# A change to a kernel

A Trainium2 kernel in Tile. Each change is traced through the code before it is run; then its result is given, and at the end why.

## The inputs

From the reference program:

~~~python
D_MODEL = 2048
BATCH = 1
SEQ = 512
DEPTH = 2
EPS = 1e-6
GRID_W = 64
HEAD_DIM = 128
ATTN_HEADS = D_MODEL // 256
KV_HEADS = max(1, ATTN_HEADS // 4)
ATTN_WIDTH = ATTN_HEADS * HEAD_DIM
KV_WIDTH = KV_HEADS * HEAD_DIM
Q_BLOCK = 128
ROPE_THETA = 10000.0
ROPE_HALF = HEAD_DIM // 2
LRU_WIDTH = D_MODEL // 2
LRU_BLOCKS = 8
LRU_BLOCK = LRU_WIDTH // LRU_BLOCKS
LRU_C = 8.0
CONV_W = 4
CONV_PAD = (2, 1)
EVEN_IN = ATTN_WIDTH + 2 * KV_WIDTH + ATTN_WIDTH + 2 * LRU_WIDTH
EVEN_MIX = ATTN_WIDTH + LRU_WIDTH
MLSTM_HEADS = 8
MLSTM_V_DIM = D_MODEL // MLSTM_HEADS
MLSTM_QK_DIM = MLSTM_V_DIM // 2
MLSTM_WIDTH = MLSTM_HEADS * MLSTM_V_DIM
MLSTM_QK_WIDTH = MLSTM_HEADS * MLSTM_QK_DIM
MLSTM_CHUNK = 128
N_GATE_SETS = 4
ODD_IN = 2 * MLSTM_QK_WIDTH + 3 * MLSTM_WIDTH + N_GATE_SETS * MLSTM_HEADS
N_EVEN = (DEPTH + 1) // 2
N_ODD = DEPTH // 2
kernel_name = 'hybrid_gqa_rglru_mlstm_encoder'
~~~

The reference program's inputs, by name, type and shape:

~~~text
x: float32 [1, 512, 2048]
norm_gain: float32 [2, 2048]
final_gain: float32 [2048]
even_w_in: float32 [1, 2048, 4608]
even_w_out: float32 [1, 2048, 2048]
q_norm_gain: float32 [1, 128]
k_norm_gain: float32 [1, 128]
conv_w: float32 [1, 4, 1024]
conv_b: float32 [1, 1024]
lru_wa: float32 [1, 2, 8, 128, 128]
lru_ba: float32 [1, 2, 1024]
lru_wx: float32 [1, 2, 8, 128, 128]
lru_bx: float32 [1, 2, 1024]
lru_lambda: float32 [1, 2, 1024]
odd_w_in: float32 [1, 2048, 8224]
odd_gate_bias: float32 [1, 4, 8]
odd_norm_gain: float32 [1, 2048]
odd_w_out: float32 [1, 2048, 2048]
~~~

## The kernel

This version passes the check below. Parts that the changes do not touch are left out, as marked.

~~~python
from collections import deque
from contextlib import ExitStack
import numpy as np
import concourse.bacc as bacc
import concourse.bass as bass
import concourse.tile as tile
from concourse import mybir
from concourse.bass_utils import run_bass_kernel_spmd
F32 = mybir.dt.float32
F32R = mybir.dt.float32r
I32 = mybir.dt.int32
AF = mybir.ActivationFunctionType
ALU = mybir.AluOpType
AX = mybir.AxisListType
P = 128
S = 512
D = 2048
NT = S // P
KT = D // P
NCH = KT // 2
EPS = 1e-6
SCALE = 128 ** -0.5
NEG = -1e30
SLOT = 1032
NSLOT = 37
PB_BA, PB_BX, PB_LAM, PB_CW, PB_CB = 0, 16, 32, 48, 80
PB_G1, PB_G2, PB_GN = 88, 104, 120
PB_GF = 136
PB_COLS = 152
class Builder:
    def __init__(self, ctx, tc, a):
# ... lines 32 to 34 left out
        self.cp = ent(tc.tile_pool(name="const", bufs=1))
        self.wp = ent(tc.tile_pool(name="wts", bufs=3))
        self.wq = ent(tc.tile_pool(name="wops", bufs=4))
        self.sp = ent(tc.tile_pool(name="slots", bufs=NSLOT))
        self.hp = ent(tc.tile_pool(name="halves", bufs=8))
        self.mp = ent(tc.tile_pool(name="small", bufs=4))
        self.bank = ent(tc.tile_pool(name="bulk", bufs=4, space=mem.PSUM))
        self.aux = ent(tc.tile_pool(name="aux", bufs=4, space=mem.PSUM))
        self.dp = ent(tc.tile_pool(name="dram", bufs=1, space=mem.DRAM))
        self.lanes = [deque(), deque()]
        self.uid = 0
    def name(self, s):
        self.uid += 1
        return f"{s}{self.uid}"
    def slot(self, s, dt=F32):
        return self.sp.tile([P, SLOT], dt, tag="slot", name=self.name(s))
    def slot2(self, s, dt=F32):
        return self.slot(s, dt)[:, 0:1024].rearrange("p (a b) -> p a b", a=2)
    def half(self, s, dt=F32):
        return self.hp.tile([P, 512], dt, tag="half", name=self.name(s))
    def psum(self, s, dt=F32):
        return self.aux.tile([P, 512], dt, tag="aux", name=self.name(s))
    def small(self, n, s, bufs=4):
        return self.mp.tile([P, n], F32, tag=f"sm_{s}", name=self.name(s), bufs=bufs)
    def const(self, shape, s, dt=F32):
        return self.cp.tile(shape, dt, tag=s, name=s)
    def add(self, lane, gen):
        self.lanes[lane].append(gen)
    def pump(self, lane, n=1):
        q = self.lanes[lane]
        while n > 0 and q:
            try:
                next(q[0])
                n -= 1
            except StopIteration:
                q.popleft()
    def drain_until(self, lane, cond):
        while not cond():
            assert self.lanes[lane], "nothing left to wait for"
            self.pump(lane)
    def rsqrt(self, dst, src, n):
        v = self.nc.vector
        b, c = self.small(n, f"rsb{n}", 2), self.small(n, f"rsc{n}", 2)
        v.tensor_scalar(out=b.bitcast(I32), in0=src.bitcast(I32), scalar1=1, scalar2=None,
                        op0=ALU.arith_shift_right)
        v.tensor_scalar(out=b.bitcast(I32), in0=b.bitcast(I32), scalar1=-1.0,
                        scalar2=float(0x5F3759DF), op0=ALU.mult, op1=ALU.add)
        for it in range(3):
            v.tensor_mul(c, b, b)
            v.scalar_tensor_tensor(out=c, in0=c, scalar=-0.5, in1=src, op0=ALU.mult, op1=ALU.mult)
            o = dst if it == 2 else b
            v.scalar_tensor_tensor(out=o, in0=c, scalar=1.5, in1=b, op0=ALU.add, op1=ALU.mult)
    def mean_rsqrt(self, dst, ssq, width, n):
        ms = self.small(n, f"ms{n}", 2)
        self.nc.vector.tensor_scalar(out=ms, in0=ssq, scalar1=1.0 / width, scalar2=EPS,
                                     op0=ALU.mult, op1=ALU.add)
        self.rsqrt(dst, ms, n)
        return ms
    def log1p_exp_neg_abs(self, x, n):
# ... lines 94 to 107 left out
        return q
    def split(self, h, l, x):
        self.nc.scalar.copy(h, x)
        self.nc.vector.tensor_sub(l, x, h.bitcast(F32))
    def mm(self, out, a, b, start, stop):
        self.nc.tensor.matmul(out, a, b, start=start, stop=stop)
    def tr(self, out, x, ident):
        self.nc.tensor.transpose(out, x, ident)
    def tr_split(self, oh, ol, xh, xl, view=None):
        for src, dst, eng in ((xh, oh, self.nc.scalar.copy), (xl, ol, self.nc.vector.tensor_copy)):
            ps = self.psum("tr", F32R)
            for i in range(4):
                c = slice(i * P, (i + 1) * P)
                self.tr(ps[:, c], src[:, c], self.identr)
            ps = ps.bitcast(F32)
            eng(dst, ps if view is None else view(ps))
    def mm3(self, out, ah, al, bh, bl, start=True, stop=True):
        self.mm(out, ah, bh, start=start, stop=False)
        self.mm(out, ah, bl, start=False, stop=False)
        self.mm(out, al, bh, start=False, stop=stop)
    def load_consts(self):
        nc, a = self.nc, self.a
        self.ident = self.const([P, P], "ident")
        self.identr = self.const([P, P], "identr", F32R)
        self.pb = self.const([P, PB_COLS], "pb")
        nc.scalar.dma_start(out=self.pb, in_=a["params"])
        nc.scalar.dma_start(out=self.ident, in_=a["ident"])
        nc.vector.tensor_copy(self.identr, self.ident)
        self.ones = self.const([P, P], "ones")
        nc.gpsimd.memset(self.ones, 1.0)
        self.rcol = self.const([P, NT], "rcol")
        self.rB = self.const([P, S], "rB")
        self.r2 = self.const([P, NT], "r2")
        self.r2s = self.const([P, NT], "r2s")
        self.ms2 = self.const([P, NT], "ms2")
        self.lamc = self.const([P, 16], "lamc")
        self.lamn = self.const([P, 16], "lamn")
        self.masks = self.const([P, 2, P], "masks")
        nc.scalar.dma_start(out=self.masks, in_=a["masks"].rearrange("m p f -> p m f"))
        self.gbias = self.const([P, 32], "gbias")
        nc.scalar.dma_start(out=self.gbias, in_=a["gate_bias"].partition_broadcast(P))
    def w_chunk(self, g, c):
        ap = g["w"]
        return ap[2 * c * P:(2 * c + 2) * P, :].rearrange("(j p) f -> p j f", p=P)
    def emit_load(self, i):
# ... lines 153 to 157 left out
        raw = self.wp.tile([P, 2, 512], F32, tag="raw", name=self.name("raw"))
        if g["lay"] == "W7":
# ... lines 160 to 165 left out
            return
        self.nc.sync.dma_start(out=raw, in_=self.w_chunk(g, c))
        self.raw[i] = raw
    def emit_split(self, i):
        if i >= len(self.steps):
            return
        g, c = self.steps[i]
        if g.get("pre"):
            g["pre"](c)
        raw = self.raw.pop(i)
        if g["lay"] == "W7":
            self.wsp[i] = self.w7_ops(*raw)
            return
        if g.get("resident") and c < 5:
            wh, wl = self.slot2("rwh", F32R), self.slot2("rwl", F32R)
        else:
            wh = self.wq.tile([P, 2, 512], F32R, tag="wh", name=self.name("wh"))
            wl = self.wq.tile([P, 2, 512], F32R, tag="wl", name=self.name("wl"))
        self.split(wh, wl, raw)
        self.wsp[i] = (wh, wl)
    def bulk_mm(self, g, ps, xs, ws, b, c):
        (xh, xl), (wh, wl) = xs, ws
        f = slice(b * P, (b + 1) * P)
        for j in range(2):
            st = c == 0 and j == 0
            sp = c == NCH - 1 and j == 1
            if g["lay"] == "T":
                self.mm3(ps, wh[:, j, f], wl[:, j, f], xh[:, j, :], xl[:, j, :], st, sp)
            else:
                self.mm3(ps, xh[:, j, f], xl[:, j, f], wh[:, j, :], wl[:, j, :], st, sp)
    def ahead(self, i, loads, splits):
        while self.nload <= i + loads:
            self.emit_load(self.nload)
            self.nload += 1
        while self.nsplit <= i + splits:
            self.emit_split(self.nsplit)
            self.nsplit += 1
    def run_steps(self, groups):
        self.steps = [(g, c) for g in groups for c in range(NCH)]
        self.raw, self.wsp = {}, {}
        self.nload = self.nsplit = 0
        self.ahead(0, 2, 1)
        i = 0
        for g in groups:
            if g["lay"] == "W7":
                self.run_w7(g, i)
                i += NCH
                continue
            g["ps"] = [None] * 4
            if g.get("resident"):
                self.run_last(g, i)
                i += NCH
                continue
            for c in range(NCH):
                self.ahead(i, 3, 2)
                ws = self.wsp.pop(i)
                for b in range(4):
                    if c == 0:
                        g["ps"][b] = self.bank.tile([P, 512], F32, tag="bulk", name=self.name("bk"))
                    self.bulk_mm(g, g["ps"][b], g["x"](c), ws, b, c)
                    if c < NCH - 1 and b == 1:
                        self.pump(0)
                if c == NCH - 1:
                    for b in range(4):
                        g["evac"](b, g["ps"][b])
                    if g.get("after"):
                        g["after"]()
                    self.pump(0)
                self.pump(1)
                i += 1
    W7 = ((0, "B", 0, 0, 0), (5, "T", 1, 0, 1), (2, "B", 1, 1, 0), (6, "T", 2, 1, 1),
          (7, "B", 3, 2, 1), (4, "T", 0, 2, 0), (3, "T", 3, 3, 0))
    def w7_sums(self, raw):
        po = self.nc.gpsimd
        s = self.slot("w7s")[:, 0:1024].rearrange("p (c q f) -> p c q f", c=2, q=4)
        r = raw.rearrange("p (c j) (h f) -> p c j h f", c=2, h=2)
        a11, a21, a12, a22 = (r[:, :, j, h, :] for j in range(2) for h in range(2))
        for q, x, y, op in ((0, a21, a22, ALU.add), (2, a11, a21, ALU.subtract),
                            (1, s[:, :, 0, :], a11, ALU.subtract), (3, a12, s[:, :, 1, :], ALU.subtract)):
            po.tensor_tensor(out=s[:, :, q, :], in0=x, in1=y, op=op)
        return s
    def w7_ops(self, raw, s):
        wh = self.wq.tile([P, 8, P], F32R, tag="wh", name=self.name("wh"))
        wl = self.wq.tile([P, 8, P], F32R, tag="wl", name=self.name("wl"))
        self.split(wh[:, 0:4, :], wl[:, 0:4, :], raw.rearrange("p j (h f) -> p (j h) f", h=2))
        self.split(wh[:, 4:8, :], wl[:, 4:8, :], s)
        return wh, wl
    def x7_ops(self, raw, first):
        po = self.nc.gpsimd
        x = raw.rearrange("p j (t s) -> p t j s", t=2)
        bh, bl, th, tl, ts = (self.slot(n, dt)[:, 0:1024].rearrange("p (q s) -> p q s", q=4) for n, dt in
                              (("bh", F32R), ("bl", F32R), ("th", F32R), ("tl", F32R), ("ts", F32)))
        po.tensor_tensor(out=ts[:, 0, :], in0=x[:, 1, 0, :], in1=x[:, 0, 0, :], op=ALU.subtract)
        po.tensor_tensor(out=ts[:, 2, :], in0=x[:, 1, 1, :], in1=x[:, 1, 0, :], op=ALU.subtract)
        po.tensor_tensor(out=ts[:, 1, :], in0=x[:, 1, 1, :], in1=ts[:, 0, :], op=ALU.subtract)
        po.tensor_tensor(out=ts[:, 3, :], in0=x[:, 0, 1, :], in1=ts[:, 1, :], op=ALU.subtract)
        b4 = [b.rearrange("p (t j) s -> p t j s", t=2) for b in (bh, bl)]
        if first:
            po.memset(bh[:, 2, :].bitcast(F32), 0.0)
            self.split(b4[0][:, 0], b4[1][:, 0], x[:, 0])
            self.split(bh[:, 3, :], bl[:, 3, :], x[:, 1, 1, :])
        else:
            self.split(b4[0], b4[1], x)
        self.split(th, tl, ts)
        return {"B": (bh, bl), "T": (th, tl)}
    def run_w7(self, g, i):
        pool, tag = (self.bank, "bulk") if g["f"] % 2 == 0 else (self.aux, "aux")
        ps = [None] * 4
        def product(n, c):
            a, kind, q, b, hf = self.W7[n]
            wh, wl = self.wsp[i + c]
            xh, xl = g["x"](c)[kind]
            out = ps[b][:, hf * 256:hf * 256 + 256]
            last = c == NCH - 1 and (b == 3 or n % 2 == 1)
            if c == 0 and b < 3 and n % 2 == 0:
                z = (xh[:, 0:4:2, :], xh[:, 1:3, :], xh[:, 2:4, :])[b]
                self.mm(ps[b].rearrange("p (h s) -> p h s", h=2), wh[:, a, :], z, start=True, stop=False)
            else:
                self.mm(out, wh[:, a, :], xh[:, q, :], start=c == 0 and b == 3, stop=False)
            self.mm(out, wh[:, a, :], xl[:, q, :], start=False, stop=False)
            self.mm(out, wl[:, a, :], xh[:, q, :], start=False, stop=last)
        for c in range(NCH):
            self.ahead(i + c, 4, 3)
            if c == 0:
                ps = [pool.tile([P, 512], F32, tag=tag, name=self.name("s7")) for _ in range(4)]
            for n in range(7):
                product(n, c)
                if c == NCH - 1 and (n % 2 or n == 6):
                    self.w7_evac(g, n // 2, ps[n // 2])
            self.wsp.pop(i + c)
            self.pump(0)
            self.pump(1)
        if g.get("after"):
            g["after"]()
    def w7_evac(self, g, b, ps):
        v, po = self.nc.vector, self.nc.gpsimd
        x = self.xres[g["f"]].rearrange("p f (t s) -> p (f t) s", t=2)
        p2 = ps.rearrange("p (h s) -> p h s", h=2)
        if b == 0:
# ... lines 305 to 313 left out
        elif b == 2:
            v.tensor_add(x[:, 1:4:2, :], x[:, 1:4:2, :], p2[:, 0:1, :].to_broadcast([P, 2, 256]))
            v.tensor_add(x[:, 1, :], x[:, 1, :], p2[:, 1, :])
        else:
            v.tensor_add(x[:, 2, :], x[:, 2, :], p2[:, 0, :])
            g["evac"]()
class Layer1(Builder):
    def x_load(self, src):
        def f(c):
            t = self.slot2("xr")
            self.nc.sync.dma_start(
                out=t, in_=src[2 * c * P:(2 * c + 2) * P, :].rearrange("(j p) s -> p j s", p=P))
            self.xraw[c] = t
        return f
    def x_split(self, c, lst, goff):
        nc = self.nc
        raw = self.xraw.pop(c)
        h, l = self.slot2("xh", F32R), self.slot2("xl", F32R)
        for j in range(2):
            k = 2 * c + j
            gcol = self.pb[:, goff + k:goff + k + 1]
            nc.scalar.activation(h[:, j, :], raw[:, j, :], AF.Copy, scale=gcol)
            nc.vector.scalar_tensor_tensor(out=l[:, j, :], in0=raw[:, j, :], scalar=gcol,
                                           in1=h[:, j, :].bitcast(F32), op0=ALU.mult, op1=ALU.subtract)
        lst.append((h, l))
        for j in range(2):
            self.square_acc(raw[:, j, :], raw[:, j, :], c == 0 and j == 0)
    def square_acc(self, sq, x, first):
        self.nc.scalar.activation(sq, x, AF.Square)
        if first:
            self.acc = self.half("acc")
            self.nc.gpsimd.tensor_copy(self.acc, sq)
        else:
            self.nc.gpsimd.tensor_tensor(out=self.acc, in0=self.acc, in1=sq, op=ALU.add)
    def row_rsqrt(self, dst, tiles):
        n = len(tiles)
        pc = self.psum("stc")
        for i, tt in enumerate(tiles):
            self.mm(pc[:, 2 * i:2 * i + 2], self.acc[:, tt * P:(tt + 1) * P], self.ones[:, 0:2],
                    start=True, stop=True)
        s = self.small(n, "rowss", 2)
        self.nc.vector.tensor_copy(s, pc[:, 0:2 * n:2])
        return self.mean_rsqrt(dst, s, D, n)
    def stats_gen(self):
        nc = self.nc
        self.row_rsqrt(self.rcol, range(NT))
        scr = self.dp.tile([NT, P], F32, tag="rscr", name="rscr")
        nc.sync.dma_start(out=scr.rearrange("t p -> p t"), in_=self.rcol)
        nc.sync.dma_start(out=self.rB.rearrange("p (t q) -> p t q", t=NT), in_=scr.partition_broadcast(P))
        yield
        self.rope_tables()
        yield
    def stats2_gen(self):
        v = self.nc.vector
        ms = self.row_rsqrt(self.r2, range(NT))
        v.tensor_mul(self.ms2, ms, self.r2)
        v.tensor_scalar(out=self.r2s, in0=self.r2, scalar1=SCALE, scalar2=None, op0=ALU.mult)
        yield
    def lam_prep(self):
        nc = self.nc
        lam = self.pb[:, PB_LAM:PB_LAM + 16]
        lp = self.log1p_exp_neg_abs(lam, 16)
        m = self.small(16, "lam_m", 1)
        nc.vector.tensor_scalar(out=m, in0=lam, scalar1=-1.0, scalar2=0.0, op0=ALU.mult, op1=ALU.max)
        nc.vector.tensor_add(m, m, lp)
        nc.vector.tensor_scalar(out=self.lamc, in0=m, scalar1=8.0, scalar2=None, op0=ALU.mult)
        nc.vector.tensor_scalar(out=self.lamn, in0=m, scalar1=-8.0, scalar2=None, op0=ALU.mult)
    def rope_tables(self):
        nc, a = self.nc, self.a
        cs = self.slot2("ropecs")
# ... lines 384 to 412 left out
    def tile_sumsq(self, dst, x, nh):
        nc = self.nc
        sq = self.half("sqt")[:, 0:nh * P]
        nc.scalar.activation(sq, x, AF.Square)
        nc.vector.tensor_reduce(out=dst, in_=sq.rearrange("p (h d) -> p h d", h=nh), op=ALU.add, axis=AX.X)
    def kv_evac(self, tt, ps):
        nc = self.nc
        if tt == 0:
            self.vh = self.slot("vh", F32R)[:, 0:1024].rearrange("p (t f) -> p t f", t=NT)
            self.vl = self.slot("vl", F32R)[:, 0:1024].rearrange("p (t f) -> p t f", t=NT)
            self.kraw = self.slot("kraw")[:, 0:1024].rearrange("p (t f) -> p t f", t=NT)
        r = self.rcol[:, tt:tt + 1]
        nc.scalar.activation(self.kraw[:, tt, :], ps[:, 0:256], AF.Copy, scale=r)
        nc.scalar.activation(self.vh[:, tt, :], ps[:, 256:512], AF.Copy, scale=r)
        nc.vector.scalar_tensor_tensor(out=self.vl[:, tt, :], in0=ps[:, 256:512], scalar=r,
                                       in1=self.vh[:, tt, :].bitcast(F32), op0=ALU.mult, op1=ALU.subtract)
# ... lines 429 to 456 left out
    def q_evac(self, g):
        def f(tt, ps):
            if tt == 0:
                self.qraw[g] = [None] * NT
            if tt % 2 == 0:
                s = self.slot2("qraw")
                self.qraw[g][tt], self.qraw[g][tt + 1] = s[:, 0, :], s[:, 1, :]
            self.nc.scalar.activation(self.qraw[g][tt], ps, AF.Copy, scale=self.rcol[:, tt:tt + 1])
        return f
# ... lines 466 to 540 left out
        def f(b, ps):
            nc = self.nc
            i = base + b // 2
            if b % 2 == 0:
                self.gate[i] = self.slot2("gate")
            gt = self.gate[i][:, b % 2, :]
            nc.vector.tensor_mul(gt, ps, self.rB)
            nc.scalar.activation(gt, gt, AF.Silu)
            if b % 2:
                self.gate_done.add(i)
                self.try_mix(i)
        return f
    def value_ready(self, i):
        self.value_done.add(i)
        if i not in self.gate_done:
            d = self.dp.tile([P, 2, S], F32, tag=f"mixd{i}", name=f"mixd{i}")
            self.nc.sync.dma_start(out=d, in_=self.mixv.pop(i))
            self.mixd[i] = d
        self.try_mix(i)
    def try_mix(self, i):
        if i in self.gate_done and i in self.value_done:
            if i in self.mixd:
                self.mixv[i] = self.slot2("mixr")
                self.nc.sync.dma_start(out=self.mixv[i], in_=self.mixd[i])
            self.nc.vector.tensor_mul(self.mixv[i], self.mixv[i], self.gate.pop(i))
            self.mixed.add(i)
    def xlru_evac(self, g):
        def f(b, ps):
            nc = self.nc
            i = 2 * g + b // 2
            if b % 2 == 0:
                self.xpad[i] = self.slot("xpad").rearrange("p (j s) -> p j s", j=2)
                nc.gpsimd.memset(self.xpad[i][:, :, 0:2], 0.0)
                nc.gpsimd.memset(self.xpad[i][:, :, 514:516], 0.0)
            nc.vector.tensor_mul(self.xpad[i][:, b % 2, 2:514], ps, self.rB)
        return f
    def lru_gen(self, i):
        nc, pb, v = self.nc, self.pb, self.nc.vector
        xp = self.xpad[i]
        xc = self.slot2("xc")
        hl, wh, wl = [None] * 2, [None] * 2, [None] * 2
        rr, ii = [None] * 2, [None] * 2
        def conv(j):
            b = 2 * i + j
            w = self.half("lwr")
            nc.sync.dma_start(out=w, in_=self.a["lru_w"][b])
            nc.scalar.activation(xc[:, j, :], xp[:, j, 0:512], AF.Identity,
                                 bias=pb[:, PB_CB + b:PB_CB + b + 1],
                                 scale=pb[:, PB_CW + 4 * b:PB_CW + 4 * b + 1])
            for t in range(1, 4):
                v.scalar_tensor_tensor(out=xc[:, j, :], in0=xp[:, j, t:t + 512],
                                       scalar=pb[:, PB_CW + 4 * b + t:PB_CW + 4 * b + t + 1],
                                       in1=xc[:, j, :], op0=ALU.mult, op1=ALU.add)
            hl[j] = self.slot2("xchl", F32R)
            self.split(hl[j][:, 0, :], hl[j][:, 1, :], xc[:, j, :])
            ws = self.slot2("lws", F32R)
            self.split(ws[:, 0, :], ws[:, 1, :], w)
            wh[j], wl[j] = ws[:, 0, :], ws[:, 1, :]
        def gates(j, d):
            b = 2 * i + j
            if d == 0:
                rr[j], ii[j] = self.slot2("lr"), self.slot2("li")
            for gi, (dst, off) in enumerate(((rr, PB_BA), (ii, PB_BX))):
                ps = self.psum("lg")
                ws = slice((2 * gi + d) * P, (2 * gi + d + 1) * P)
                self.mm3(ps, wh[j][:, ws], wl[j][:, ws], hl[j][:, 0, :], hl[j][:, 1, :])
                col = off + 2 * b + d
                v.tensor_scalar(out=dst[j][:, d, :], in0=ps, scalar1=pb[:, col:col + 1], scalar2=None, op0=ALU.add)
        conv(0)
        yield
# ... lines 611 to 626 left out
        for j in range(2):
            for d in range(2):
                nc.gpsimd.tensor_tensor(out=ii[j][:, d, :], in0=ii[j][:, d, :], in1=xc[:, j, :], op=ALU.mult)
        yield
        for j in range(2):
# ... lines 632 to 634 left out
            for d in range(2):
                e2 = self.half("le2")
                nc.gpsimd.tensor_tensor(out=e2, in0=rr[j][:, d, :], in1=rr[j][:, d, :], op=ALU.mult)
                v.scalar_tensor_tensor(out=tau[j][:, d, :], in0=e2, scalar=1.0, in1=tau[j][:, d, :],
                                       op0=ALU.add, op1=ALU.mult)
        yield
        yield
        for j in range(2):
            nc.scalar.activation(tau[j], tau[j], AF.Sqrt)
            nc.gpsimd.tensor_tensor(out=ii[j], in0=ii[j], in1=tau[j], op=ALU.mult)
        yield
        yield
        y = self.slot2("y")
        for j in range(2):
            v.tensor_tensor_scan(out=tau[j][:, 0, :], data0=rr[j][:, 0, :], data1=ii[j][:, 0, :],
                                 initial=0.0, op0=ALU.mult, op1=ALU.add)
            v.tensor_tensor_scan(out=tau[j][:, 1, ::-1], data0=rr[j][:, 1, ::-1], data1=ii[j][:, 1, ::-1],
                                 initial=0.0, op0=ALU.mult, op1=ALU.add)
            nc.gpsimd.tensor_tensor(out=y[:, j, :], in0=tau[j][:, 0, :], in1=tau[j][:, 1, :], op=ALU.add)
        self.mixv[4 + i] = y
        self.value_ready(4 + i)
        yield
    def mix_split(self, c):
        for ln in (0, 1):
            if c not in self.mixed:
                self.drain_until(ln, lambda: c in self.mixed or not self.lanes[ln])
        assert c in self.mixed
        self.ms.append(self.x7_ops(self.mixv.pop(c), not self.ms))
    def res_pre(self, f, src, first=None):
        def pre(c):
            if first:
                first(c)
            if c == 2:
                t = self.slot2("xres")
                self.nc.sync.dma_start(
                    out=t, in_=src[2 * f * P:(2 * f + 2) * P, :].rearrange("(j p) s -> p j s", p=P))
                self.xres[f] = t
        return pre
    def out_pre(self, fg, first, src):
        def f(c):
            if fg == 0:
                first(c)
            if c == 4:
                for i in (2 * fg, 2 * fg + 1):
                    t = self.slot2("xres")
                    self.nc.sync.dma_start(
                        out=t, in_=src[2 * i * P:(2 * i + 2) * P, :].rearrange("(j p) s -> p j s", p=P))
                    self.xres[i] = t
        return f
    def out1_evac(self, f):
        def evac():
            self.nc.sync.dma_start(
                out=self.x2d[2 * f * P:(2 * f + 2) * P, :].rearrange("(j p) s -> p j s", p=P),
                in_=self.xres.pop(f))
        return evac
class Layer2(Layer1):
    def gates_load(self):
        nc = self.nc
        raw = self.half("wgr").rearrange("p (k f) -> p k f", k=KT)
        nc.sync.dma_start(out=raw, in_=self.a["odd_w_in"][:, 8192:8224].rearrange("(k p) f -> p k f", p=P))
        self.wg = []
        for i in range(2):
            w = self.slot("wg", F32R)[:, 0:1024].rearrange("p (k f) -> p k f", k=8)
            nc.gpsimd.memset(w[:, :, 64:128].bitcast(F32), 0.0)
            self.split(w[:, :, 0:32], w[:, :, 32:64], raw[:, 8 * i:8 * i + 8, :])
            self.wg.append(w)
    def gates_gen(self):
        nc, v = self.nc, self.nc.vector
        ps = self.psum("gt")
        for k in range(KT):
            xh, xl = self.x2s[k // 2]
            self.mm(ps, self.wg[k // 8][:, k % 8, :], xh[:, k % 2, :], start=k == 0, stop=False)
            self.mm(ps, self.wg[k // 8][:, k % 8, :], xl[:, k % 2, :], start=False, stop=k == KT - 1)
            if k % 4 == 3:
                yield
# ... lines 710 to 712 left out
        ps = self.psum("gt")
        for tt in range(NT):
            self.tr(ps[:, tt * 64:(tt + 1) * 64], gt[0:64, tt * P:(tt + 1) * P], self.ident[0:64, 0:64])
        raw = self.half("gtr")[:, 0:256].rearrange("p (t f) -> p t f", t=NT)
# ... lines 717 to 727 left out
        pad = self.half("gpad")
        nc.gpsimd.memset(pad, 0.0)
        il = pad[:, 0:512].rearrange("p (w t f) -> p w t f", w=2, t=NT)
        for d in range(2):
# ... lines 732 to 735 left out
        for w in range(2):
            pt = self.psum("gT")
            for tt in range(NT):
                self.tr(pt[0:64, tt * P:(tt + 1) * P], il[:, w, tt, :], self.ident)
            rows.append(pt)
        fm = self.slot2("gfm")
        am = self.slot2("gam")
        oz = self.slot2("goz")
        nc.gpsimd.memset(fm[0:64], 0.0)
        nc.gpsimd.memset(oz[0:64, 0, :], 1.0)
        nc.gpsimd.memset(oz[0:64, 1, :], 0.0)
        F, M, a, em = fm[0:64, 0, :], fm[0:64, 1, :], am[0:64, 0, :], am[0:64, 1, :]
        lf = rows[1]
# ... lines 749 to 758 left out
        nc.scalar.activation(em, em, AF.Exp, scale=-1.0)
        v.tensor_scalar(out=F, in0=M, scalar1=-1.0, scalar2=None, op0=ALU.mult)
        self.negm = self.dp.tile([16, S], F32, tag="negm", name="negm")
        nc.sync.dma_start(out=self.negm[0:8, :], in_=F[0:8])
        nc.sync.dma_start(out=self.negm[8:16, :], in_=F[32:40])
        yield
        cols = []
        for w in range(2):
            pt = self.psum("gC")
            for tt in range(NT):
                self.tr(pt[:, tt * 64:(tt + 1) * 64], am[0:64, w, tt * P:(tt + 1) * P],
                                    self.ident[0:64, 0:64])
            cols.append(pt)
        self.acol = self.const([P, NT, 40], "acol")
        self.ecol = self.const([P, NT, 40], "ecol")
        nc.scalar.copy(self.acol, cols[0][:, 0:256].rearrange("p (t f) -> p t f", t=NT)[:, :, 0:40])
        for tt in range(NT):
            v.tensor_scalar(out=self.ecol[:, tt, :], in0=cols[1][:, tt * 64:tt * 64 + 40],
                            scalar1=self.ms2[:, tt:tt + 1], scalar2=None, op0=ALU.mult)
        yield
    def qk_evac(self, p):
        def f(b, ps):
            t = self.slot2("qk", F32R)
            self.split(t[:, 0, :], t[:, 1, :], ps)
            self.qk[p, b] = t
        return f
    def v_evac(self, p):
        def f(tt, ps):
            nc = self.nc
            t = self.slot("vv", F32R).rearrange("p (w h d) -> p w h d", w=2, h=2)
            r = self.r2[:, tt:tt + 1]
            v2 = ps.rearrange("p (h d) -> p h d", h=2)
            nc.scalar.activation(t[:, 0, :, 0:256], v2, AF.Copy, scale=r)
            nc.vector.scalar_tensor_tensor(out=t[:, 1, :, 0:256], in0=v2, scalar=r,
                                           in1=t[:, 0, :, 0:256].bitcast(F32), op0=ALU.mult, op1=ALU.subtract)
            nc.gpsimd.memset(t[:, 0, :, 256:258].bitcast(F32), 1.0)
            nc.gpsimd.memset(t[:, 1, :, 256:258].bitcast(F32), 0.0)
            self.v2[p, tt] = t
        return f
    def o_evac(self, p):
        def f(tt, ps):
            nc = self.nc
            if tt == 0:
                self.need_h(p)
                self.ssqh[p] = self.small(8, "ssqh", 2)
            hb = self.hfb[p][tt // 2][:, tt % 2, :]
            s = self.half("sig")
            nc.scalar.activation(s, ps, AF.Sigmoid, scale=self.r2[:, tt:tt + 1])
            nc.vector.tensor_mul(hb, hb, s)
            for h in range(2):
                hs = slice(h * 256, (h + 1) * 256)
                nc.scalar.activation(s[:, hs], hb[:, hs], AF.Square,
                                     accum_out=self.ssqh[p][:, 2 * tt + h:2 * tt + h + 1])
            if tt == NT - 1:
                self.rh[p] = self.small(8, "rh", 2)
                self.mean_rsqrt(self.rh[p], self.ssqh[p], 256, 8)
        return f
    def z_evac(self, p):
        def f(tt, ps):
            nc = self.nc
            hb = self.hfb[p][tt // 2][:, tt % 2, :]
            s = self.half("slz")
            nc.scalar.activation(s, ps, AF.Silu, scale=self.r2[:, tt:tt + 1])
            for h in range(2):
                hs = slice(h * 256, (h + 1) * 256)
                nc.vector.scalar_tensor_tensor(out=hb[:, hs], in0=hb[:, hs],
                                               scalar=self.rh[p][:, 2 * tt + h:2 * tt + h + 1],
                                               in1=s[:, hs], op0=ALU.mult, op1=ALU.mult)
        return f
    def hT_gen(self, p):
        nc = self.nc
        hb = self.hfb.pop(p)
        for j in range(4):
            k = 4 * p + j
# ... lines 833 to 836 left out
            if j % 2 == 0:
                t = self.slot2("hT")
            nc.scalar.activation(t[:, j % 2, :], ps, AF.Copy, scale=self.pb[:, PB_GN + k:PB_GN + k + 1])
            if j % 2:
                yield
                nc.sync.dma_start(out=self.hTd[(k - 1) * P:(k + 1) * P, :].rearrange("(j p) s -> p j s", p=P),
                                  in_=t)
                self.hT_stored.add(k // 2)
    def need_h(self, p):
        if p not in self.h_done:
            self.drain_until(0, lambda: p in self.h_done)
    def head_gen(self, p, e):
        nc, v = self.nc, self.nc.vector
        h = 2 * p + e
        q, k = self.qk.pop((p, e)), self.qk.pop((p, 2 + e))
        nm, dg = self.slot2("nm"), self.slot2("dg")
        nc.sync.dma_start(out=nm, in_=self.negm[h:16:8, :].partition_broadcast(P))
        for d in range(2):
            nc.gpsimd.tensor_tensor(out=dg[:, d, :].rearrange("p (b t) -> p b t", b=NT),
                                    in0=nm[:, d, :].rearrange("p (b t) -> p b t", b=NT),
                                    in1=self.masks[:, d, :].unsqueeze(1).to_broadcast([P, NT, P]), op=ALU.add)
# ... lines 858 to 865 left out
        for j in range(NT):
            lo, hi = j * P, (j + 1) * P
            ps = self.psum("ST")
            js = slice(lo, hi)
            self.mm3(ps, k[:, 0, js], k[:, 1, js], q[:, 0, :], q[:, 1, :])
            dd = self.slot("dd")
            nf, nb = 512 - lo, hi
# ... lines 873 to 883 left out
            v.scalar_tensor_tensor(out=dd[:, nf:nf + nb], in0=ps[:, 0:hi], scalar=rs, in1=dd[:, nf:nf + nb],
                                   op0=ALU.mult, op1=ALU.mult)
            self.split(wf[j][0], wf[j][1], dd[:, 0:nf])
            self.split(wb[j][0], wb[j][1], dd[:, nf:nf + nb])
            yield
        if e == 0:
            self.hfb[p] = [self.slot2("hfb") for _ in range(2)]
        for i in range(NT):
            pf, pk = self.psum("nf"), self.psum("nb")
            for j in range(i + 1):
                vv = self.v2[p, j]
                c = slice((i - j) * P, (i - j + 1) * P)
                self.mm3(pf[:, 0:258], wf[j][0][:, c], wf[j][1][:, c], vv[:, 0, e, :], vv[:, 1, e, :],
                         j == 0, j == i)
            for j in range(i, NT):
                vv = self.v2[p, j]
                c = slice(i * P, (i + 1) * P)
                self.mm3(pk[:, 0:258], wb[j][0][:, c], wb[j][1][:, c], vv[:, 0, e, :], vv[:, 1, e, :],
                         j == i, j == NT - 1)
            st = self.small(4, "den", 4)
            for d, ps in enumerate((pf, pk)):
                v.tensor_scalar(out=st[:, d:d + 1], in0=ps[:, 256:257], scalar1=-1.0, scalar2=None, op0=ALU.mult)
                v.scalar_tensor_tensor(out=st[:, d:d + 1], in0=ps[:, 256:257], scalar=st[:, d:d + 1],
                                       in1=self.ecol[:, i, 32 * d + h:32 * d + h + 1], op0=ALU.max, op1=ALU.max)
            v.reciprocal(st[:, 2:4], st[:, 0:2])
            hb = self.hfb[p][i // 2][:, i % 2, e * 256:(e + 1) * 256]
            nc.scalar.activation(hb, pf[:, 0:256], AF.Copy, scale=st[:, 2:3])
            v.scalar_tensor_tensor(out=hb, in0=pk[:, 0:256], scalar=st[:, 3:4], in1=hb, op0=ALU.mult, op1=ALU.add)
            yield
        if e == 1:
            self.h_done.add(p)
            for j in range(NT):
                self.v2.pop((p, j))
    def h_split(self, c):
        for ln in (0, 1):
            if c not in self.hT_stored:
                self.drain_until(ln, lambda: c in self.hT_stored or not self.lanes[ln])
        raw = self.slot2("hTr")
        self.nc.sync.dma_start(out=raw, in_=self.hTd[2 * c * P:(2 * c + 2) * P, :]
                               .rearrange("(j p) s -> p j s", p=P))
        h, l = self.slot2("hh", F32R), self.slot2("hl", F32R)
        self.split(h, l, raw)
        self.hs.append((h, l))
    def out2_evac(self, fg):
        def f(b, ps):
            i = 2 * fg + b // 2
            self.out2_add(4 * fg + b, slice(0, S), ps)
            for j in range(2):
                k = 2 * i + j
                if b % 2:
                    self.nc.gpsimd.tensor_scalar(out=self.xres[i][:, j, :], in0=self.xres[i][:, j, :],
                                                 scalar1=self.pb[:, PB_GF + k:PB_GF + k + 1], scalar2=1.0,
                                                 op0=ALU.mult, op1=ALU.mult)
        return f
    def out2_add(self, k, cs, ps):
        x3 = self.xres[k // 2][:, k % 2, cs]
        self.nc.vector.tensor_add(x3, x3, ps)
        sq = self.half("sq3")[:, cs]
        self.nc.scalar.activation(sq, x3, AF.Square)
        if k == 0:
            self.acc = self.half("acc3")
            self.nc.gpsimd.tensor_copy(self.acc[:, cs], sq)
        else:
            eng = self.nc.vector if k >= 12 else self.nc.gpsimd
            eng.tensor_tensor(out=self.acc[:, cs], in0=self.acc[:, cs], in1=sq, op=ALU.add)
    def run_last(self, g, i0):
        nc = self.nc
        for c in range(2, NCH):
            self.ahead(i0 + c, 1, 0)
        for hf in range(2):
            cs = slice(hf * 256, (hf + 1) * 256)
            for b in range(4):
                ps = self.bank.tile([P, 512], F32, tag="bulk", name=self.name("bk"))
                f = slice(b * P, (b + 1) * P)
                for c in range(NCH):
                    (xh, xl), (wh, wl) = g["x"](c), self.wsp[i0 + c]
                    for j in range(2):
                        self.mm3(ps[:, 0:256], wh[:, j, f], wl[:, j, f], xh[:, j, cs], xl[:, j, cs],
                                 c == 0 and j == 0, c == NCH - 1 and j == 1)
                    if c % 4 == 3:
                        self.pump(0)
                self.out2_add(12 + b, cs, ps[:, 0:256])
            r = self.small(2, "r3", 2)
            self.row_rsqrt(r, (2 * hf, 2 * hf + 1))
            dg = self.half("diag")[:, 0:256]
            for i in range(2):
                nc.vector.tensor_scalar(out=dg[:, i * P:(i + 1) * P], in0=self.ident, scalar1=r[:, i:i + 1],
                                        scalar2=None, op0=ALU.mult)
            pr = self.psum("rB")
            self.mm(pr[:, 0:256], self.ones, dg, start=True, stop=True)
            rb = self.half("rb3")[:, 0:256]
            nc.scalar.copy(rb, pr[:, 0:256])
            for i in (6, 7, 0, 1, 2, 3, 4, 5):
                for j in range(2):
                    k = 2 * i + j
                    x3 = self.xres[i][:, j, cs]
                    if k >= 12:
                        nc.vector.scalar_tensor_tensor(out=x3, in0=x3, scalar=self.pb[:, PB_GF + k:PB_GF + k + 1],
                                                       in1=rb, op0=ALU.mult, op1=ALU.mult)
                    else:
                        eng = nc.gpsimd if j and i % 2 else nc.vector
                        eng.tensor_tensor(out=x3, in0=x3, in1=rb, op=ALU.mult)
                (nc.sync if i % 2 else nc.scalar).dma_start(
                    out=self.a["out"][2 * i * P:(2 * i + 2) * P, cs].rearrange("(j p) s -> p j s", p=P),
                    in_=self.xres[i][:, :, cs])
    def build(self):
        a = self.a
        self.qraw, self.qT, self.xpad, self.gate, self.mixv, self.mixd = {}, {}, {}, {}, {}, {}
        self.gate_done, self.value_done, self.mixed = set(), set(), set()
        self.xres, self.xraw, self.x1s, self.x2s, self.ms, self.hs = {}, {}, [], [], [], []
        self.qk, self.v2, self.hfb, self.ssqh, self.rh = {}, {}, {}, {}, {}
        self.h_done, self.hT_stored = set(), set()
        self.rq = [self.const([P, 16], f"rq{g}") for g in range(2)]
        self.x2d = self.dp.tile([D, S], F32, tag="x2d", name="x2d")
        self.hTd = self.dp.tile([D, S], F32, tag="hTd", name="hTd")
        self.load_consts()
        w1, wo1, w2, wo2 = a["even_w_in"], a["even_w_out"], a["odd_w_in"], a["odd_w_out"]
        def grp(w, lo, lay, x, evac, **kw):
            return dict(w=w[:, lo:lo + 512], lay=lay, x=x, evac=evac, **kw)
        def kv_pre(c):
            self.x_split(c, self.x1s, PB_G1)
            if c == 4:
                self.lam_prep()
            if c == NCH - 1:
                add(0, self.stats_gen())
        def qk_pre(c):
            self.x_split(c, self.x2s, PB_G2)
            if c == NCH - 1:
                add(0, self.stats2_gen())
                add(0, self.gates_gen())
        x1, x2 = self.x1s.__getitem__, self.x2s.__getitem__
        mx, hx = self.ms.__getitem__, self.hs.__getitem__
        add = self.add
        groups = [grp(w1, 1024, "tok", x1, self.kv_evac, pre=kv_pre, ld=self.x_load(a["xT"]),
                      after=lambda: add(0, self.k_gen()))]
        def after_q(g):
            def f():
                add(0, self.q_gen(g))
                add(0, self.attn_gen(g))
            return f
        def after_lru(g):
            def f():
                add(1, self.lru_gen(2 * g))
                add(1, self.lru_gen(2 * g + 1))
            return f
        L = [grp(w1, 2560 + 512 * g, "T", x1, self.xlru_evac(g), after=after_lru(g)) for g in range(2)]
        Q = [grp(w1, 512 * g, "tok", x1, self.q_evac(g), after=after_q(g)) for g in range(2)]
        GA = [grp(w1, 1536 + 512 * g, "T", x1, self.gate_evac(2 * g)) for g in range(2)]
        GL = [grp(w1, 3584 + 512 * g, "T", x1, self.gate_evac(4 + 2 * g)) for g in range(2)]
        groups += [Q[0], L[0], L[1], Q[1], GL[0], GL[1], GA[0], GA[1]]
        order = [0, 1, 4, 5, 6, 7, 2, 3]
        built = iter(order)
        def mix_next():
            self.mix_split(next(built))
        def early(c):
            if c >= 2:
                mix_next()
        def late(c):
            if c >= 6:
                mix_next()
        groups[-1]["pre"] = early
        groups += [dict(w=wo1[:, 256 * f:256 * f + 256], lay="W7", f=f, order=order, x=mx, evac=self.out1_evac(f),
                        pre=self.res_pre(f, a["xT"], None if f else late)) for f in range(8)]
        groups[-3]["after"] = self.gates_load
        def qkw(p):
            g = grp(w2, 0, "T", x2, self.qk_evac(p))
            g["wqk"] = (256 * p, 1024 + 256 * p)
            if p == 0:
                g["pre"], g["ld"] = qk_pre, self.x_load(self.x2d)
            return g
        def after_v(p):
            def f():
                add(0, self.head_gen(p, 0))
                add(0, self.head_gen(p, 1))
            return f
        QK = [qkw(p) for p in range(4)]
        V = [grp(w2, 2048 + 512 * p, "tok", x2, self.v_evac(p), after=after_v(p)) for p in range(4)]
        O = [grp(w2, 4096 + 512 * p, "tok", x2, self.o_evac(p)) for p in range(4)]
        Z = [grp(w2, 6144 + 512 * p, "tok", x2, self.z_evac(p), after=lambda p=p: add(1, self.hT_gen(p)))
             for p in range(4)]
        groups += [QK[0], V[0], QK[1], V[1], O[0], Z[0], QK[2], V[2], O[1], Z[1], QK[3], V[3],
                   O[2], Z[2], O[3], Z[3]]
        groups += [grp(wo2, 512 * f, "T", hx, self.out2_evac(f), pre=self.out_pre(f, self.h_split, self.x2d),
                       resident=f == 3) for f in range(4)]
        self.run_steps(groups)
    def w_chunk(self, g, c):
        if "wqk" in g:
            lo = g["wqk"]
            w = self.a["odd_w_in"][2 * c * P:(2 * c + 2) * P, :]
            return [w[:, l:l + 256].rearrange("(j p) f -> p j f", p=P) for l in lo]
        return super().w_chunk(g, c)
    def emit_load(self, i):
        if i < len(self.steps) and "wqk" in self.steps[i][0]:
            g, c = self.steps[i]
            if g.get("ld"):
                g["ld"](c)
            raw = self.wp.tile([P, 2, 512], F32, tag="raw", name=self.name("raw"))
            for j, ap in enumerate(self.w_chunk(g, c)):
                self.nc.sync.dma_start(out=raw[:, :, 256 * j:256 * j + 256], in_=ap)
            self.raw[i] = raw
        else:
            super().emit_load(i)
_INS = ("xT", "params", "ident", "masks", "gate_bias", "rope_c", "rope_s", "qk_gain", "lru_w",
        "even_w_in", "even_w_out", "odd_w_in", "odd_w_out")
def _build(arrays):
    nc = bacc.Bacc("TRN2", target_bir_lowering=False, num_devices=1,
                   dynamic_dma_scratch_size=1024)
    a = {n: nc.dram_tensor(f"in_{n}_dram", arrays[n].shape, F32, kind="ExternalInput").ap() for n in _INS}
    a["out"] = nc.dram_tensor("out_dram", (D, S), F32, kind="ExternalOutput").ap()
    with tile.TileContext(nc) as tc:
        with ExitStack() as ctx:
            b = Layer2(ctx, tc, a)
            b.build()
    return nc
def _rope_tables():
    t = np.arange(S)
    half = 64
    inv = np.float32(10000.0) ** (-np.arange(0, half, 2, dtype=np.float32) / np.float32(half))
    row = (t // 64).astype(np.float32)[:, None] * inv
    col = (t % 64).astype(np.float32)[:, None] * inv
    c = np.concatenate([np.cos(row), np.cos(row), np.cos(col), np.cos(col)], axis=1)
    s = np.concatenate([-np.sin(row), np.sin(row), -np.sin(col), np.sin(col)], axis=1)
    return np.ascontiguousarray(c, np.float32), np.ascontiguousarray(s, np.float32)
def _swap(g):
    return g.reshape(2, 2, 32)[:, ::-1].reshape(128)
def kernel(**inputs):
    i = {k: np.asarray(v) for k, v in inputs.items()}
    x = i["x"][0]
    def cols(v):
        return v.reshape(-1, P).T
    def cols2(v):
        return v.reshape(2, 8, P).transpose(2, 1, 0).reshape(P, 16)
# ... lines 1116 to 1120 left out
    s = np.arange(P)
    masks = np.stack([np.where(s[:, None] <= s[None, :], 0.0, NEG),
                      np.where(s[:, None] >= s[None, :], 0.0, NEG)]).astype(np.float32)
    rc, rs = _rope_tables()
    gq, gk = i["q_norm_gain"][0], i["k_norm_gain"][0]
# ... lines 1126 to 1145 left out
~~~

## The check

Each version is built for the chip and then run in the instruction-level simulator with its race detector on. The run must end, and the outputs must be finite and agree with the reference within bounds. A version can fail by a data race, a semaphore race, a deadlock, NaN or inf, wrong values, a read of memory that it has not written, or a refusal by the build. The simulator fills memory that was never written with NaN and refuses most reads of bytes that still belong to an earlier tile. Tile gives a tile its slot at its first write; tiles of one tag take their slots in the order in which the code first writes them, while other ready work may be reordered; a deadlock over slots is found when the kernel is built.

## Change 1, to the kernel above

~~~diff
--- before.py
+++ after.py
@@ -269,7 +269,7 @@
         self.split(th, tl, ts)
         return {"B": (bh, bl), "T": (th, tl)}
     def run_w7(self, g, i):
-        pool, tag = (self.bank, "bulk") if g["f"] % 2 == 0 else (self.aux, "aux")
+        pool, tag = (self.bank, "bulk") if (g["f"] + g.get("flip", 0)) % 2 == 0 else (self.aux, "aux")
         ps = [None] * 4
         def product(n, c):
             a, kind, q, b, hf = self.W7[n]
@@ -670,10 +670,8 @@
                     out=t, in_=src[2 * f * P:(2 * f + 2) * P, :].rearrange("(j p) s -> p j s", p=P))
                 self.xres[f] = t
         return pre
-    def out_pre(self, fg, first, src):
+    def out_pre(self, fg, src):
         def f(c):
-            if fg == 0:
-                first(c)
             if c == 4:
                 for i in (2 * fg, 2 * fg + 1):
                     t = self.slot2("xres")
@@ -921,23 +919,35 @@
         raw = self.slot2("hTr")
         self.nc.sync.dma_start(out=raw, in_=self.hTd[2 * c * P:(2 * c + 2) * P, :]
                                .rearrange("(j p) s -> p j s", p=P))
-        h, l = self.slot2("hh", F32R), self.slot2("hl", F32R)
-        self.split(h, l, raw)
-        self.hs.append((h, l))
-    def out2_evac(self, fg):
-        def f(b, ps):
-            i = 2 * fg + b // 2
-            self.out2_add(4 * fg + b, slice(0, S), ps)
+        first = not self.hs
+        self.hs.append(self.x7_ops(raw, first))
+        if first:
+            self.b12 = self.b12_split(raw)
+    def b12_split(self, raw):
+        b = self.const([P, 2, 256], "b12", F32R)
+        self.split(b[:, 0, :], b[:, 1, :], raw[:, 0, 256:512])
+        return b[:, 0, :], b[:, 1, :]
+    def h_op(self, c, j, hf):
+        if c == 0 and j == 0 and hf == 1:
+            return self.b12
+        return tuple(t[:, 2 * hf + j, :] for t in self.hs[c]["B"])
+    def out2_evac(self, f):
+        def evac():
+            x = self.xres[f]
             for j in range(2):
-                k = 2 * i + j
-                if b % 2:
-                    self.nc.gpsimd.tensor_scalar(out=self.xres[i][:, j, :], in0=self.xres[i][:, j, :],
-                                                 scalar1=self.pb[:, PB_GF + k:PB_GF + k + 1], scalar2=1.0,
-                                                 op0=ALU.mult, op1=ALU.mult)
-        return f
+                k = 2 * f + j
+                self.out2_square(k, slice(0, S))
+                self.nc.gpsimd.tensor_scalar(out=x[:, j, :], in0=x[:, j, :], scalar2=1.0, op0=ALU.mult,
+                                             scalar1=self.pb[:, PB_GF + k:PB_GF + k + 1], op1=ALU.mult)
+            self.nc.sync.dma_start(out=self.x3d[2 * f * P:(2 * f + 2) * P, :].rearrange("(j p) s -> p j s", p=P),
+                                   in_=self.xres.pop(f))
+        return evac
     def out2_add(self, k, cs, ps):
         x3 = self.xres[k // 2][:, k % 2, cs]
         self.nc.vector.tensor_add(x3, x3, ps)
+        self.out2_square(k, cs)
+    def out2_square(self, k, cs):
+        x3 = self.xres[k // 2][:, k % 2, cs]
         sq = self.half("sq3")[:, cs]
         self.nc.scalar.activation(sq, x3, AF.Square)
         if k == 0:
@@ -948,7 +958,13 @@
             eng.tensor_tensor(out=self.acc[:, cs], in0=self.acc[:, cs], in1=sq, op=ALU.add)
     def run_last(self, g, i0):
         nc = self.nc
-        for c in range(2, NCH):
+        for c in self.hs:
+            c.pop("T")
+        for i in range(6):
+            self.xres[i] = self.slot2("xres")
+            nc.scalar.dma_start(out=self.xres[i], in_=self.x3d[2 * i * P:(2 * i + 2) * P, :]
+                                .rearrange("(j p) s -> p j s", p=P))
+        for c in range(NCH):
             self.ahead(i0 + c, 1, 0)
         for hf in range(2):
             cs = slice(hf * 256, (hf + 1) * 256)
@@ -956,9 +972,10 @@
                 ps = self.bank.tile([P, 512], F32, tag="bulk", name=self.name("bk"))
                 f = slice(b * P, (b + 1) * P)
                 for c in range(NCH):
-                    (xh, xl), (wh, wl) = g["x"](c), self.wsp[i0 + c]
+                    wh, wl = self.wsp[i0 + c]
                     for j in range(2):
-                        self.mm3(ps[:, 0:256], wh[:, j, f], wl[:, j, f], xh[:, j, cs], xl[:, j, cs],
+                        xh, xl = g["x"](c, j, hf)
+                        self.mm3(ps[:, 0:256], wh[:, j, f], wl[:, j, f], xh, xl,
                                  c == 0 and j == 0, c == NCH - 1 and j == 1)
                     if c % 4 == 3:
                         self.pump(0)
@@ -996,6 +1013,7 @@
         self.rq = [self.const([P, 16], f"rq{g}") for g in range(2)]
         self.x2d = self.dp.tile([D, S], F32, tag="x2d", name="x2d")
         self.hTd = self.dp.tile([D, S], F32, tag="hTd", name="hTd")
+        self.x3d = self.dp.tile([D, S], F32, tag="x3d", name="x3d")
         self.load_consts()
         w1, wo1, w2, wo2 = a["even_w_in"], a["even_w_out"], a["odd_w_in"], a["odd_w_out"]
         def grp(w, lo, lay, x, evac, **kw):
@@ -1063,8 +1081,20 @@
              for p in range(4)]
         groups += [QK[0], V[0], QK[1], V[1], O[0], Z[0], QK[2], V[2], O[1], Z[1], QK[3], V[3],
                    O[2], Z[2], O[3], Z[3]]
-        groups += [grp(wo2, 512 * f, "T", hx, self.out2_evac(f), pre=self.out_pre(f, self.h_split, self.x2d),
-                       resident=f == 3) for f in range(4)]
+        h_built = iter(range(NCH))
+        def h_next():
+            self.h_split(next(h_built))
+        def early2(c):
+            if c >= 2:
+                h_next()
+        def late2(c):
+            if c >= 6:
+                h_next()
+        groups[-1]["pre"] = early2
+        groups += [dict(w=wo2[:, 256 * f:256 * f + 256], lay="W7", f=f, order=range(NCH), x=hx,
+                        flip=1, evac=self.out2_evac(f), pre=self.res_pre(f, self.x2d, None if f else late2))
+                   for f in range(6)]
+        groups.append(grp(wo2, 1536, "T", self.h_op, None, resident=True, pre=self.out_pre(3, self.x2d)))
         self.run_steps(groups)
     def w_chunk(self, g, c):
         if "wqk" in g:
~~~

### Trace

1. The hunks, in order.
 - `run_w7`: the PSUM pool parity becomes `g["f"] + g.get("flip", 0)`, choosing tag "bulk" or tag "aux" (4 buffers each).
 - `out_pre`: loses `first`.
 - `h_split`: calls `x7_ops` (slots bh, bl, th, tl, ts) instead of making two slots, plus `b12_split` on the first call.
 - `b12_split`, `h_op`: new const tile "b12" [P, 2, 256], and an accessor over `hs[c]["B"]`.
 - `out2_evac`: per-f; squares, scales, stores xres to DRAM `x3d`. `out2_square` is factored out.
 - `run_last`: pops "T", reloads xres 0..5 from x3d, runs `ahead` from c = 0, reads operands by `g["x"](c, j, hf)`.
 - `build`: x3d; `early2` as pre of Z[3]; six W7 groups f = 0..5 with `flip=1`, `late2` as first of f = 0; one resident group at column 1536.

2. Indices of the output features. Six W7 groups of 256 columns cover 0..1535, which is xres 0..5, k = 0..11. The resident group covers 1536..2047, k = 12..15, matching `self.out2_add(12 + b, cs, ...)` and `out_pre(3, ...)`, which loads xres 6 and 7. The gain for k < 12 is applied in `out2_evac` after the square, and `run_last` multiplies those by `rb` only. These agree.

3. Is the zeroed quarter of chunk 0 handled? `x7_ops` with first True does `po.memset(bh[:, 2, :]...)` and never writes bl[:, 2, :]. The q index is 2t + j. The W7 products take "B" with q 0, 1, 3; z at b = 0 takes xh[0] and xh[2], and xh[2] is zero. `h_op(0, 0, 1)` would be index 2, and it returns `self.b12` instead, written from `raw[:, 0, 256:512]`, which is j = 0, tokens 256..511. No unwritten byte is read, and the value is right.

4. New operands. `x7_ops` runs on GpSimd over SBUF only; the b12 split is ScalarE then VectorE on SBUF. The x3d round trip is through a DRAM tile that Tile tracks, and the stores precede the loads in code. `self.xres.pop(f)` follows both `out2_square` calls, which read `self.xres[f]`. Legal.

5. SBUF space, in bytes per partition. Slots 37 × 4128 = 152736; raw 3 × 4096 = 12288; wh and wl 8 × 4096 = 32768; halves 16384; sum 214176. The printed consts total about 7008, and b12 adds 2048: 223232. Against 224 KiB = 229376 less the 1024 scratch (about 228,200), about 5,000 remain for the small pool. Its printed tags at widths 2, 4, 8, 16 take roughly 1.3 KiB; some tags lie in left-out lines, so the total cannot be closed exactly, but nothing printed exceeds it.

6. Slots. `early2` runs h_split(0..5) while Z[3] frees x2s[c] pair by pair. At h_split(5): x2s[5..7] 6, hs 20, new 6, hfb(3) 2, total 34. At h_split(7), emitted at f = 0, c = 4: hs 28, xres 1, w7s 2 (f0 c = 7 and f1 c = 0), new 6, total 37. That equals NSLOT, and raw(6) and ts(6) are released by their own splits. In the last W7 group, rwh/rwl of resident chunk 0 are written from step c = 5, when T of chunks 0..4 has had its last reader. In `run_last`: B 16, xres 8, rw 10, total 34. The slot tag has no cycle.

7. PSUM now. For f = 0 the parity is (0 + 1) % 2 = 1, so `pool, tag` is `(self.aux, "aux")`. Four s7 tiles take all 4 aux buffers. Their first writes are the c = 0 products (every b appears: `W7` has b = 0, 0, 1, 1, 2, 2, 3). Their last readers are the `w7_evac` calls, guarded by `if c == NCH - 1 and ...`. So aux is fully held from c = 0 until c = 7 of f = 0. Who else writes an aux tile in that span, and does c = 7 depend on it?

8. The span's dependencies. The product at c = 6 reads hs[6], and at c = 7 hs[7]. hs[7] comes from `h_split(7)`, whose raw load reads hTd rows 14·P..16·P. Those rows are stored by `hT_gen(3)` at j = 3: k = 15, `self.hT_stored.add(k // 2)` = 7. `hT_gen(3)` is added only by `after` of Z[3], at its c = 7.

9. When its pieces are emitted. At Z[3], c = 7: `after()` adds the generator, `pump(0)` has nothing, then `self.pump(1)` runs it once. hT_gen(2) was already drained to the end, because h_split(5) needed its k = 11 store and the generator then falls off its loop. So this pump takes hT_gen(3) through j = 0 and j = 1 to the first `yield`. Two transposed tiles are now ahead of the s7 tiles in code.
 Next, `run_w7` for f = 0: `self.ahead(i + c, 4, 3)` at c = 0 makes splits up to c = 3. `late2` does nothing below 6, so nothing drains the lane. The four s7 tiles are made and written by the seven products. Only then does `self.pump(1)` resume hT_gen(3): store for k = 13 (index 6), then j = 2 and j = 3, each with its own `ps`.

10. Which pool holds that `ps`? The lines that create it (833 to 836) are left out. What is printed: `ps` is what a ScalarE Copy with a PB_GN scale reads into `hT` after a turn from token-major `hb` to feature-major rows of hTd, and it is made once per j. The printed transposes in generators use `self.psum(...)`, tag "aux" (`gates_gen`, `tr_split`), while "bulk" is allocated in the printed lines only by the group loops. In the version before, no W7 aux group overlapped this generator: all its `out2` groups ran on bulk.

11. With `ps` in aux, the order of first writes in tag "aux" is hT j = 0, hT j = 1, s7 × 4, hT j = 2, hT j = 3. The j = 2 tile needs a buffer, and all four belong to s7. The earliest s7 release follows `w7_evac(g, 0, ...)` at c = 7 after n = 1. That needs the products 0 and 1 of c = 7, hence hs[7], hence the hTd store at k = 15, hence hT j = 2 and j = 3. The chain closes on itself. Reordering of ready work does not help, since j = 2's tile cannot pass the s7 tiles in its tag.

12. Could the two be separated by the layer-1 pattern? There f = 0 has no flip and sits in bulk, so lane generators keep aux while `late` waits for them. Aux groups begin at f = 1, after `mix_split` has drained what it needs. The flip removes that separation for f = 0 of layer 2, the one group whose operands are still being produced.

13. Weighing. Indices, b12, x3d, slots and gains hold. The one fault is the aux cycle between the f = 0 accumulators and hT_gen(3), present on every schedule and met when the kernel is built. It rests on `ps` being an aux tile, which the printed lines strongly suggest but do not show. The forecast is a deadlock over PSUM slots.

Verdict before the run: it deadlocks (chance of passing: 9 in 100).

### Result

The version deadlocked.

~~~text
DeadlockException: Deadlock detected!
Tile hT1922_12749 (needed by I-12750, InstMatmult from kernel.py::115) is waiting for a slot of tag 'aux' of pool 'aux' (bufs=4); all of that tag's slots are held by s71918_12723, s71919_12724, s71920_12725, s71921_12726.
Tile raw1962_13025 (needed by I-13026, InstDMACopy from kernel.py::162) is waiting for a slot of tag 'raw' of pool 'wts' (bufs=3); all of that tag's slots are held by raw1927_12790, raw1939_12866, raw1951_12942.
Tile wh1956_12978 (needed by I-12980, InstTensorCopy from kernel.py::110) is waiting for a slot of tag 'wh' of pool 'wops' (bufs=4); all of that tag's slots are held by wh1937_12839, wh1947_12888, wh1949_12915, wh1953_12949.
If the tiles on a line above must be live at the same time, raise bufs= for their tag or give some of them another tag.
  line 1172, in kernel: nc = _build(arrays)
  line 1123, in _build: with tile.TileContext(nc) as tc:
~~~

## Trying a fix

Step 11 found this. The waiting tile hT1922 of tag `aux` is its j = 2 tile, and s71918 to s71921 are the four f = 0 accumulators; the `raw` and `wh` lines are likely consequences. A repair must keep f = 0 out of `aux`, so `flip=1` goes.

~~~diff
--- before.py
+++ after.py
@@ -1093,5 +1093,5 @@
         groups[-1]["pre"] = early2
         groups += [dict(w=wo2[:, 256 * f:256 * f + 256], lay="W7", f=f, order=range(NCH), x=hx,
-                        flip=1, evac=self.out2_evac(f), pre=self.res_pre(f, self.x2d, None if f else late2))
+                        evac=self.out2_evac(f), pre=self.res_pre(f, self.x2d, None if f else late2))
                    for f in range(6)]
         groups.append(grp(wo2, 1536, "T", self.h_op, None, resident=True, pre=self.out_pre(3, self.x2d)))
~~~

With `flip` absent, f = 0 takes `bulk` after `z_evac` frees it, leaving `aux` to `hT_gen(3)`. That generator is drained by `h_split(7)` before f = 1 writes `aux`; f = 5 ends on `aux`, and `run_last` starts on `bulk`. No tile is added. Slots still peak at 37 of 37 and `b12` uses SBUF, with some small tags unseen; a hidden space or numerical fault is the main remaining risk, judged modest. Chance of passing: 82 in 100.

The patched version passed the check.

The run confirms that dropping `flip=1` cures the fault and that the check finds no other fault behind it; the patched version was not run on a chip. It gives up only the swapped pool parity, leaving `g.get("flip", 0)` always 0.

Two wordings need correction. "must keep f = 0 out of `aux`": running `hT_gen(3)` to its end before the accumulators are written would break the cycle too. "drained by `h_split(7)`": the `self.pump(1)` calls at c = 0 and c = 1 of f = 0 had already finished it.

## Why change 1 failed

The deciding rule is the check's: tiles of one tag are first written in code order, and a tile waits until a slot of its tag is freed. Here that freeing needed the waiting tile itself.

Before the change the layer-2 output groups accumulated in "bulk", so `hT_gen(3)` kept aux to itself. In layer 1 the same parity line was safe, since f = 0 sat in bulk.

On a chip. The build stops while the instructions are being ordered, so no program exists and nothing reaches a chip.

The trace in hindsight. The forecast was right, by the right cause. Steps 7 to 11 decided it.

Three side remarks of the trace are false, and none changes the forecast. Step 4 says that `x7_ops` runs on GpSimd, but its `self.split` calls run on ScalarE and VectorE. Step 6's 34 at h_split(5) omits the w7s slot of f = 0, c = 0, whose load is emitted just before; by the trace's own way of counting w7s the total is 35, still below 37. Step 9 says that h_split(5) drained hT_gen(2), but the `self.pump(1)` calls at c = 0 and c = 1 of O[3] had already run it to its end.

Step 10 rested on left-out lines for the pool of `ps`; the message settles it, since the waiting hT tile is of tag 'aux'. The w7s count in step 6 also rested on left-out lines; the patched version keeps those slots and completes.

To carry over. When tiles hold every slot of a tag until later work releases them, check whether that work depends on another tile of the same tag that the code first writes after them.
